# A change to a kernel

A Trainium2 kernel in raw Bass. Each change is traced through the code before it is run; then its result is given, and at the end why.

## The inputs

From the reference program:

~~~python
D_MODEL = 1024
BATCH = 1
SEQ = 256
DEPTH = 1
GRID_W = 64
CTX_LEN = 256
HEAD_DIM = 64
A_HEADS = 4
A_KV_HEADS = 2
A_WIDTH = A_HEADS * HEAD_DIM
A_KV_WIDTH = A_KV_HEADS * HEAD_DIM
HY_WIDTH = 256
HY_ORDER = 2
HY_IN = (HY_ORDER + 1) * HY_WIDTH
HY_BANDS = 16
HY_EMB_DIM = 1 + 2 * HY_BANDS
HY_HIDDEN = 64
HY_FILTER_CH = 2 * HY_ORDER * HY_WIDTH
HY_FAST_DECAY = 0.3
HY_SLOW_DECAY = 1.5
HY_TARGET = 1e-2
D_HEADS = 4
D_VALUE_DIM = 2 * HEAD_DIM
D_WIDTH = D_HEADS * D_VALUE_DIM
D_QK_WIDTH = D_HEADS * 2 * HEAD_DIM
MIX_WIDTH = A_WIDTH + HY_WIDTH + D_WIDTH
IN_SPLITS = (A_WIDTH, A_WIDTH + A_KV_WIDTH, A_WIDTH + 2 * A_KV_WIDTH, A_WIDTH + 2 * A_KV_WIDTH + HY_IN, A_WIDTH + 2 * A_KV_WIDTH + HY_IN + D_QK_WIDTH, A_WIDTH + 2 * A_KV_WIDTH + HY_IN + 2 * D_QK_WIDTH)
IN_WIDTH = A_WIDTH + 2 * A_KV_WIDTH + HY_IN + 2 * D_QK_WIDTH + D_WIDTH
D_FF = 2816
ROPE_THETA = 10000.0
Q_BLOCK = 128
EPS = 1e-6
DEPTH_2 = 2
HEAD_DIM_2 = D_MODEL // 16
SB_HEADS = 6
def setup_inputs(seed=0):
    out = dict(first_inputs(seed))
    for name, value in second_inputs(seed + 1).items():
        if name != "x":
            out[name + "_2"] = value
    return out
def setup_inputs(seed=0):
    import zlib
    import numpy as np
    out = dict(_drawn_inputs(seed))
    spreads = {}
    factors = {'norm1_g': 7.772,
     'norm2_g': 6.061,
     'qn_a': 8.0,
     'kn_a': 8.0,
     'qn_d': 8.0,
     'kn_d': 8.0,
     'lam_q1': 7.451,
     'lam_k1': 8.0,
     'lam_q2': 7.361,
     'lam_k2': 8.0,
     'hy_conv_b': 4.648,
     'hy_fb3': 5.408,
     'hy_freq': 8.0,
     'g_out': 6.52,
     'ffn_conv_b': 8.0,
     'sb_qn_g_2': 8.0,
     'sb_kn_g_2': 8.0,
     'ml_conv_b_2': 4.542,
     'ml_i_b_2': 64.0,
     'sg_vn_g_2': 64.0,
     'sg_b_2': 64.0,
     'out_g_2': 14.049,
     'norm2_g_2': 28.017}
    for name, (base, spread) in spreads.items():
        noise = np.random.default_rng([zlib.crc32(name.encode()), seed]).standard_normal(out[name].shape)
        drawn = base * np.exp(spread * noise) if base else spread * noise
        out[name] = jnp.asarray(drawn.astype(out[name].dtype))
    for name, factor in factors.items():
        out[name] = (out[name] * factor).astype(out[name].dtype)
    return out
~~~

## The kernel

This version passes the check below. Parts that the changes do not touch are left out, as marked.

~~~python
import math
from contextlib import ExitStack
import numpy as np
import concourse.bass as bass
from concourse import mybir
ALU = mybir.AluOpType
ACT = mybir.ActivationFunctionType
F32 = mybir.dt.float32
U32 = mybir.dt.uint32
AX = mybir.AxisListType
P = 128
D = 1024
KC = D // P
T = 256
TB = T // P
HD = 64
# ... lines 17 to 19 left out
X_COLS = A_COLS + 128 + 512
# ... lines 21 to 23 left out
IN_TILES = [(0, 384), (384, 384), (768, 512), (1280, 512), (1792, 256)]
# ... lines 25 to 29 left out
LAYERS = 2
# ... lines 31 to 33 left out
Z_COLS = 2444
# ... lines 35 to 41 left out
WSLOTS = 3
WSIZE = 4096
# ... lines 44 to 56 left out
MAIN = WSLOTS * WSIZE + 4096
# ... lines 58 to 63 left out
def gated_before(m):
    slots = PAIRS_U - 2 - FIRST_GATED
    return min(GBATCHES, max(0, -(-(m - FIRST_GATED) * GBATCHES // slots)))
# ... lines 67 to 79 stand in the diff
C1 = {}
_at = 0
for _name, _n in [("bmod", 48), ("n1g", 8), ("n2g", 8), ("hcw", 18), ("hcb", 6), ("gout", 8),
# ... lines 83 to 88 left out
for _name, _n in [("n1g", 8), ("n2g", 8), ("mcw", 24), ("mcb", 6), ("outg", 8), ("qg", 1), ("kg", 1),
# ... lines 90 to 93 left out
class Jobs:
    def __init__(self, full, free):
        self.full, self.free = full, free
        self.placed = [{} for _ in range(LAYERS + 1)]
# ... lines 98 to 104 left out
    def wait_full(self, eng, name):
        bank, n = self.where[name]
        eng.wait_ge(self.full[bank], n + 1)
    def wait_read(self, eng, name):
        bank, n = self.where[name]
        eng.wait_ge(self.free[bank], n + 1)
class Steps:
    def __init__(self, eng, sem):
        self.eng, self.sem, self.n = eng, sem, 0
    def __call__(self, ins):
        self.wait(self.later(ins))
    def later(self, ins):
        self.n += 1
        ins.then_inc(self.sem, 1)
# ... lines 119 to 121 left out
def build(nc, ins, out):
    ctx = ExitStack()
    with ctx:
# ... lines 125 to 131 left out
        jobs = Jobs(psum_full, psum_free)
        XT = sb("XT", [P, KC, T])
        HT = sb("HT", [P, KC, T])
        arena = sb("arena", [P, ARENA])
        WR = arena[:, 0:WSLOTS * WSIZE].rearrange("p (n c) -> p n c", n=WSLOTS)
        SQF = arena[:, WSLOTS * WSIZE:MAIN]
# ... lines 138 to 151 left out
        rstd = sb("rstd", [P, 2, T])
# ... lines 153 to 207 left out
        AC = view(cc_at + 4096, 2, 512)
# ... lines 209 to 211 left out
        CP2 = take(C2_COLS)
        wa_at = a_at[0]
        Z = take(TB, Z_COLS)
# ... lines 215 to 224 left out
        KEYS = SQF[:, 2048:4096]
# ... lines 226 to 240 left out
        GR = [SQF[:, n * D:(n + 1) * D] for n in range(4)] + [take(D) for _ in range(RING - 4)]
# ... lines 242 to 246 left out
        RC = small[:, 80:82]
# ... lines 248 to 250 left out
        S1 = {n: sem(n) for n in (
            "consts_in", "x_in", "ctx_in", "silu_exp", "y_done", "filters_in", "windows_in", "rows_in", "params_in", "gain_in",
            "silu_c_ready", "x_squared", "ctx_squared", "sq_rooted", "normed", "h_ready", "sine_in",
            "sine_out", "filter_abs", "filter_norm", "lam_dots", "lam_exps", "heads_squared", "heads_mean",
# ... lines 255 to 262 stand in the diff
            "onehot", "g_stored", "w_first", "acts_in", "v_used", "row_acts", "yp_ready",
            "yp_used", "x_done", "rows_used")
        S2 = {n: sem(n) for n in LAYER_NAMES}
# ... lines 266 to 268 left out
        def s(name):
            return S1[name] if name in S1 else S2[name]
        def since(name):
            return now[0] * COUNTS.get(name, 0)
# ... lines 273 to 275 left out
        def begin_layer(layer):
            now[0] = layer
            jobs.stage(layer + 1)
        ctx.enter_context(nc.allow_non_contiguous_dma("layouts"))
        block = ctx.enter_context(nc.Block())
        loads, first_tile = [], []
# ... lines 282 to 289 left out
        def mod_rows(t):
            return SQF[:, 3072 + (t % 2) * 512:3584 + (t % 2) * 512] if t >= MODS_BEFORE_ATTENTION else \
# ... lines 292 to 306 left out
        def _(pe):
# ... lines 308 to 322 left out
            def weights(src, width):
                n = len(loads)
                if callable(src):
                    src = src(now[0])
                tile = {"src": src, "width": width, "n": n, "last": None}
# ... lines 328 to 334 left out
            def square_sums(name, slot, ready=None):
                ps = begin(name)
                for k in range(KC):
                    if ready and k % 2 == 0:
                        pe.wait_ge(ready[0], ready[1] + k // 2 + 1)
                    last = mm(ps[:, 0:T], ONES, SQ[:, slot, k, :], k == 0, k == KC - 1)
                end(last, name)
# ... lines 342 to 362 left out
            def token_job(name, w, lhs, b, c0, width, ready=None, banks=range(8)):
                ps = begin(name, banks)
                for k in range(KC):
                    if ready:
                        pe.wait_ge(ready[0], ready[1] + k + 1)
                    last = mm(ps[:, 0:width], lhs[:, k, b * P:(b + 1) * P], w[:, k, c0:c0 + width],
                              k == 0, k == KC - 1)
                end(last, name)
            def transposes(name, parts, rows=P, banks=range(8)):
                ps = begin(name, banks)
                for j, part in enumerate(parts):
                    last = pe.transpose(ps[0:rows, j * P:(j + 1) * P], part, IDENT)
                end(last, name)
# ... lines 376 to 455 left out
            for t in range(2):
                c0 = X_COLS + 384 * t
# ... lines 458 to 499 left out
            def values(i):
                kind, b, h = ITEMS[i]
                jobs.wait_read(pe, f"pt{i}")
                c, width = ((h // 2) * HD, HD) if kind == "A" else (128 + h * P, P)
# ... lines 504 to 585 left out
            def up(f):
                tile, w = weights(ins["w_up"][f], WSIZE)
                w = w.rearrange("p (k n) -> p k n", k=KC)
                channel_job(f"fa{f}", w, HT, [0, P], range(4), (s("h_ready"), KC + 1) if f == 0 else None)
                used_up.append(tile)
                channel_job(f"fv{f}", w, HT, [2 * P, 3 * P], range(4))
            def down(f):
                tile, w = weights(ins["w_down"][f], 2 * D)
# ... lines 594 to 610 left out
            down(FC // 2 - 1)
            jobs.wait_full(pe, "down3")
            for layer in range(LAYERS):
# ... lines 614 to 620 stand in the diff
                    w = w.rearrange("p (k n) -> p k n", k=KC)
                    for b in range(TB):
# ... lines 623 to 631 stand in the diff
                    for j in range(3):
# ... lines 633 to 638 stand in the diff
                mm(ps[:, 0:MLH], LE, LF[:, 0, :], True, True)
                mm(ps[:, MLH:2 * MLH], ONES, LF[:, 0, :], True, False)
                end(mm(ps[:, MLH:2 * MLH], LE, LF[:, 1, :], False, True), "bc")
                token_tile(0)
# ... lines 643 to 647 left out
                token_tile(1)
# ... lines 649 to 669 left out
                def sb_exponents(h):
                    pe.wait_ge(s("sb_spm"), since("sb_spm") + h + 1)
# ... lines 672 to 676 left out
                def sb_values(h):
                    pe.wait_ge(s("sb_w"), since("sb_w") + h + 1)
# ... lines 679 to 692 left out
                def scores_between():
                    pe.wait_ge(s("sbk_ready"), since("sbk_ready") + 1)
# ... lines 695 to 738 left out
                for g in range(4):
# ... lines 740 to 743 left out
                    open_job(f"lo{g}", g, out_tiles[g // 2][1], HT, [g % 2 * 256, g % 2 * 256 + P], range(4, KC))
                for g in (0, 1):
                    jobs.wait_read(pe, f"y2t{g}")
                for g in range(4):
                    if g % 2 == 1:
                        used_up.append(out_tiles[g // 2][0])
                    close_job(f"lo{g}", out_tiles[g // 2][1], HT, [g % 2 * 256, g % 2 * 256 + P], range(4))
                square_sums("ls2", 0, (s("l_squared"), since("l_squared") + 4))
                pe.wait_ge(s("keys_in"), since("keys_in") + 16)
                def sub_scores(t, b):
# ... lines 754 to 757 left out
                        last = mm(ps[:, j * NK:(j + 1) * NK], QP[:, 4 * t + j, b * P:(b + 1) * P],
                                  KEYS[:, (4 * t + j) * NK:(4 * t + j + 1) * NK], True, True)
# ... lines 760 to 767 stand in the diff
                        if j == 1:
                            used_up.append(tile)
                        channel_job(f"pq{2 * t + j}", w, XG, [j * 256, j * 256 + P],
                                    ready=(s("x_weighted"), since("x_weighted")) if t == 0 and j == 0 else None)
                        if t:
# ... lines 773 to 779 stand in the diff
                    for a in range(2):
                        if a == 1:
                            used_up.append(tile)
                        ps = begin(f"u{2 * q + a}", LOWER)
                        for x in range(2):
                            c = (2 * a + x) * P
                            for k in range(KC):
                                last = mm(ps[:, x * TD:(x + 1) * TD], w[:, k, c:c + P], HT[:, k, 0:TD],
# ... lines 788 to 806 left out
                def expert_values(q):
                    tile, w = weights(lambda layer: ins["peer_v_2"].rearrange("l e d -> (l e) d")[
                        bass.ds(layer * EXPERTS + q * (4 * P), 4 * P), :].rearrange("(a j) d -> j a d", a=4), WSIZE)
# ... lines 810 to 818 left out
                    tile["last"] = (s("v_used"), since("v_used") + q + 1)
# ... lines 820 to 849 left out
        def _(act):
# ... lines 851 to 856 left out
            def copy_out(name, dst, src):
                jobs.wait_full(act, name)
                act.activation(dst, src, ACT.Copy).then_inc(psum_free[jobs.where[name][0]], 1)
            def bank(name):
                return psum[jobs.where[name][0]]
            def free(name):
                return psum_free[jobs.where[name][0]]
            act.wait_ge(s("params_in"), 32)
            act.activation(CE[:, :, :], CS[:, :, :], ACT.Exp, scale=-1.0).then_inc(s("silu_exp"), 1)
            def modulation_row(t):
# ... lines 867 to 869 left out
                act.activation(mod_rows(t), bank(f"modr{t}")[:, :], ACT.Copy).then_inc(free(f"modr{t}"), 1)
# ... lines 871 to 884 left out
            act.activation(SQ[:, 0, :, :], XT[:, :, :], ACT.Square).then_inc(s("x_squared"), 1)
            modulation_row(3)
            act.wait_ge(s("consts_in"), 16)
            root("sq_rooted", rstd[:, 0, :], lambda: jobs.wait_read(act, "ssx"))
# ... lines 889 to 891 left out
            root("sq_rooted", rstd[:, 1, :], lambda: jobs.wait_read(act, "ssc"))
# ... lines 893 to 932 left out
            for g in range(3):
                jobs.wait_full(act, f"ut{g}")
                act.activation(U[:, :, g * 256:(g + 1) * 256],
                               bank(f"ut{g}")[:, :].rearrange("p (b c) -> p b c", b=TB),
                               ACT.Copy).then_inc(free(f"ut{g}"), 1)
# ... lines 938 to 967 left out
            def scaled_out(name, dst, g, col):
                jobs.wait_full(act, name)
                for j in range(2):
                    last = act.activation(dst[:, 2 * g + j, :], bank(name)[:, j * T:(j + 1) * T], ACT.Copy,
                                          scale=col(2 * g + j))
                last.then_inc(free(name), 1)
            for g in (0, 1):
                scaled_out(f"yt{g}", HT, g, lambda c: CP[:, C1["gout"] + c:C1["gout"] + c + 1])
# ... lines 976 to 979 left out
            for g in (2, 3):
                scaled_out(f"yt{g}", HT, g, lambda c: CP[:, C1["gout"] + c:C1["gout"] + c + 1])
            for g in range(4):
                jobs.wait_read(act, f"wo{g}")
                act.activation(SQ[:, 0, 2 * g:2 * g + 2, :], XT[:, 2 * g:2 * g + 2, :], ACT.Square
                               ).then_inc(s("x_squared"), 1)
            root("sq_rooted", rstd[:, 0, :], lambda: jobs.wait_read(act, "ss2"))
            shifted(2, HT, 24)
# ... lines 988 to 992 left out
            for layer in range(LAYERS):
                for g in range(4):
                    jobs.wait_read(act, f"y{g}" if layer else f"down{g}")
                begin_layer(layer)
                def squares(g):
                    act.activation(SQ[:, 0, 2 * g:2 * g + 2, :], XT[:, 2 * g:2 * g + 2, :], ACT.Square
                                   ).then_inc(s("l_squared"), 1)
# ... lines 1000 to 1009 stand in the diff
                steps(act.activation(GA[:, 6:8, 0:MLH], GA[:, 6:8, 0:MLH], ACT.Exp, scale=-1.0))
                act.activation(GA[:, 6:8, 0:MLH], GA[:, 6:8, 0:MLH], ACT.Ln, bias=1.0).then_inc(s("gate_ln"), 1)
                jobs.wait_read(act, "z41")
                act.activation(Z[:, :, MLO0:MLO0 + 384], Z[:, :, MLO0:MLO0 + 384], ACT.Exp,
                               scale=-1.0).then_inc(s("o_exp"), 1)
                act.wait_ge(s("ml_conv"), since("ml_conv") + 1)
                act.activation(SQF[:, 0:1536], MQ.rearrange("p c t -> p (c t)"), ACT.Exp,
                               scale=-1.0).then_inc(s("ml_exp"), 1)
# ... lines 1018 to 1020 left out
                steps(act.activation(Z[:, :, SG0:SG0 + 512], Z[:, :, SG0:SG0 + 512], ACT.Gelu_apprx_tanh))
                act.activation(SQF[:, 3072:3584].rearrange("p (b c) -> p b c", b=TB),
                               Z[:, :, SG0 + 256:SG0 + 512], ACT.Square).then_inc(s("sg_squared"), 1)
# ... lines 1024 to 1027 left out
                act.activation(SQF[:, 1536:3072].rearrange("p (b c) -> p b c", b=TB), Z[:, :, 0:768],
                               ACT.Square).then_inc(s("sbk_squared"), 1)
                root("sbk_rooted", small[:, 0:32], lambda: act.wait_ge(s("sbk_mean"), since("sbk_mean") + 1))
                act.wait_ge(s("ml_d"), since("ml_d") + 1)
                act.activation(ML_W[:, :, :], ML_W[:, :, :], ACT.Exp, scale=-1.0).then_inc(s("ml_w"), 1)
                jobs.wait_read(act, "mt")
# ... lines 1034 to 1040 stand in the diff
                    for j in range(2):
                        c = C2["qg"] if 2 * g + j < 3 else C2["kg"]
                        last = act.activation(QK2[:, 2 * g + j, :], bank(name)[:, j * T:(j + 1) * T], ACT.Copy,
                                              scale=CP2[:, c:c + 1])
                    last.then_inc(free(name), 1)
                z_out(3, [1])
                for h in range(SBH):
                    jobs.wait_full(act, f"sz{h}")
                    last = steps.later(act.activation(SB_W[:, h, :], bank(f"sz{h}")[:, 0:384], ACT.Abs))
                    if h % 3 == 2:
                        steps.wait(last)
                        done = steps.later(act.activation(SB_W[:, h - 2:h + 1, :], SB_W[:, h - 2:h + 1, :],
                                                          ACT.Exp, scale=-1.0))
                steps.wait(done)
                for h in range(0, SBH, 2):
                    act.activation(SB_W[:, h:h + 2, :], SB_W[:, h:h + 2, :], ACT.Ln, bias=1.0
                                   ).then_inc(s("sb_exp"), 1)
                y2_squares = SQF[:, 0:2048].rearrange("p (b c) -> p b c", b=TB)
                act.wait_ge(s("y2_done"), since("y2_done") + 1)
# ... lines 1060 to 1062 left out
                for h in range(SBH):
                    jobs.wait_read(act, f"se{h}")
                    act.activation(SB_W[:, h, :], SB_W[:, h, :], ACT.Exp).then_inc(s("sb_wexp"), 1)
# ... lines 1066 to 1068 left out
                for h in range(SBH):
                    copy_out(f"so{h}", Y2[:, :, h * HD:(h + 1) * HD],
# ... lines 1071 to 1074 left out
                for g in (2, 3):
                    scaled_out(f"y2t{g}", HT, g, lambda c: CP2[:, C2["outg"] + c:C2["outg"] + c + 1])
                act.wait_ge(s("y2_mean"), since("y2_mean") + 2)
                act.activation(y2_stats[:, :, 0:SBH], y2_stats[:, :, 0:SBH], ACT.Sqrt).then_inc(s("y2_rooted"), 1)
                for g in (0, 1):
                    scaled_out(f"y2t{g}", HT, g, lambda c: CP2[:, C2["outg"] + c:C2["outg"] + c + 1])
                act.dma_start(KEYS, ins["peer_keys_2"][bass.ds(layer * P, P), :]).then_inc(s("keys_in"), 16)
# ... lines 1082 to 1084 left out
                root("l_rooted", rstd[:, 0, :], lambda: jobs.wait_read(act, "ls2"))
                def sub_scores(t, b):
                    name = f"sc{b}{t}"
                    jobs.wait_full(act, name)
                    act.activation(SC[:, b, t * 512:(t + 1) * 512], bank(name)[:, :], ACT.Copy,
                                   scale=RC[:, b:b + 1]).then_inc(free(name), 1)
                for t in range(4):
                    for j in range(2):
                        m = 2 * t + j
# ... lines 1094 to 1100 stand in the diff
                sub_scores(3, 0)
                def row_activations(g):
                    act.wait_ge(s("row_summed"), since("row_summed") + POOL_ROWS)
# ... lines 1104 to 1116 left out
                def gate_onehots(n):
                    act.wait_ge(s("onehot_raw"), since("onehot_raw") + n + 1)
                    for x in range(BATCH):
                        at = n * BATCH + x
                        rows = OH[:, 2 * (n % 2), x, :]
                        last = act.activation(rows, rows, ACT.Copy, scale=SELT[:, 2, at:at + 1])
                    last.then_inc(s("onehot"), 1)
                def gates_out(n):
                    jobs.wait_full(act, f"g{n}")
                    i = 2 * pairs_before(n)
                    act.activation(
                        WA[:, i:XTILES, n * BATCH:(n + 1) * BATCH].rearrange("p i t -> p t i"),
                        bank(f"g{n}")[:, :].rearrange("p (x i) -> p x i", x=BATCH)[:, :, i:XTILES], ACT.Copy
                        ).then_inc(s("g_stored"), 1)
                for half in range(2):
                    copy_out(f"xn{half}", XNS[0:ROW_TOKENS, half * 512:(half + 1) * 512],
# ... lines 1133 to 1137 left out
                for m in range(PAIRS_U):
# ... lines 1139 to 1144 left out
                    if m == SELECT_AFTER + 1:
# ... lines 1146 to 1150 left out
                        act.wait_ge(s("gate_moved"), layer * 32 + 16)
# ... lines 1152 to 1162 left out
        def _(dve):
            begin_block()
            steps = Steps(dve, steps_dve)
            def bank(name):
                return psum[jobs.where[name][0]]
            def free(name):
                return psum_free[jobs.where[name][0]]
            def reading(name):
                jobs.wait_full(dve, name)
                return bank(name)
            def col(name, n=0):
                return CP[:, C1[name] + n:C1[name] + n + 1]
            def col2(name, n=0):
                return CP2[:, C2[name] + n:C2[name] + n + 1]
            def mean_square(name, slot):
                ps = reading(name)
                dve.tensor_scalar(rstd[:, slot, :], ps[:, 0:T], 1.0 / D, EPS, ALU.mult, ALU.add
                                  ).then_inc(free(name), 1)
# ... lines 1181 to 1272 left out
            def context_out(t):
                c0, width = IN_TILES[t]
# ... lines 1275 to 1390 left out
            for i in range(len(ITEMS) + 1):
# ... lines 1392 to 1406 left out
                if i == 10:
# ... lines 1408 to 1411 left out
                    dve.sem_inc(s("y_done"), 1)
# ... lines 1413 to 1423 left out
            dve.sem_inc(s("y_done"), 1)
# ... lines 1425 to 1435 left out
            for g in range(4):
                ps = reading(f"wo{g}")
                for j in range(2):
                    m = 2 * g + j
                    last = dve.scalar_tensor_tensor(XT[:, m, :], ps[:, j * T:(j + 1) * T], MOD[:, 16 + m, 0:1],
                                                    XT[:, m, :], ALU.mult, ALU.add)
# ... lines 1442 to 1444 left out
            mean_square("ss2", 0)
            normed_stream(2, HT, XT, 0, 2)
            def conv_gate(f):
                ps = reading(f"fa{f}")
                if f >= 2:
                    dve.wait_ge(s("gelu_a"), f - 1)
                for j in range(2):
                    c = 2 * f + j
                    a, src = AC[:, f % 2, j * T:(j + 1) * T], ps[:, j * T:(j + 1) * T]
                    steps(dve.tensor_scalar(a, src, col("fcw", FC + c), col("fcb", c), ALU.mult, ALU.add))
                    steps(dve.scalar_tensor_tensor(a[:, 1:T], src[:, 0:T - 1], col("fcw", c), a[:, 1:T],
                                                   ALU.mult, ALU.add))
                    last = dve.scalar_tensor_tensor(a[:, 0:T - 1], src[:, 1:T], col("fcw", 2 * FC + c),
# ... lines 1458 to 1462 left out
                dve.sem_inc(s("conv_a"), 1)
            def gate(f):
                ps = reading(f"fv{f}")
                dve.wait_ge(s("gelu_a"), f + 1)
                dve.tensor_tensor(GT[:, f % 2, :], ps[:, :], AG[:, f % 2, :], ALU.mult
# ... lines 1468 to 1473 stand in the diff
                gate(f - 1)
            gate(FC // 2 - 1)
            for n in range(4):
                ps = reading(f"down{n}")
                for j in range(2):
                    m = 2 * n + j
                    last = dve.scalar_tensor_tensor(XT[:, m, :], ps[:, j * T:(j + 1) * T], MOD[:, 40 + m, 0:1],
# ... lines 1481 to 1499 stand in the diff
                jobs.wait_read(dve, "z41")
                dve.tensor_tensor(GA[:, 4:6, 0:12], Z[:, :, IF0:IF0 + 12],
                                  bc(CP2[:, C2["ifb"]:C2["ifb"] + 12].unsqueeze(1), P, TB, 12), ALU.add
# ... lines 1503 to 1520 stand in the diff
                                         ALU.min, ALU.subtract).then_inc(s("gate_lf"), 1)
                dve.wait_ge(s("o_exp"), since("o_exp") + 1)
                o = Z[:, :, MLO0:MLO0 + 384]
                steps(dve.tensor_scalar(o, o, 1.0, None, ALU.add))
                steps(dve.reciprocal(o, o))
                dve.wait_ge(s("ml_exp"), since("ml_exp") + 1)
                e = SQF[:, 0:1536]
                steps(dve.tensor_scalar(e, e, 1.0, None, ALU.add))
                steps(dve.reciprocal(e, e))
# ... lines 1530 to 1533 left out
                ps = reading("bc")
# ... lines 1535 to 1539 left out
                steps(dve.tensor_reduce(small[:, 24:32], heads(SQF[:, 3072:3584], 8), AX.X, ALU.add))
                ps = reading("at")
# ... lines 1542 to 1545 left out
                ps = reading("mt")
                dve.tensor_tensor(GA[:, 10:12, 0:MLH], ps[:, 0:12].rearrange("p (b h) -> p b h", b=TB), BC,
                                  ALU.add).then_inc(free("mt"), 1)
                dve.wait_ge(s("sbk_squared"), since("sbk_squared") + 1)
                steps(dve.tensor_reduce(small[:, 0:24], heads(SQF[:, 1536:3072], 24), AX.X, ALU.add))
                dve.tensor_scalar(small[:, 0:32], small[:, 0:32], 1.0 / HD, EPS, ALU.mult, ALU.add
                                  ).then_inc(s("sbk_mean"), 1)
# ... lines 1553 to 1562 left out
                dve.sem_inc(s("ml_d"), 1)
                dve.wait_ge(s("sbk_rooted"), since("sbk_rooted") + 1)
# ... lines 1565 to 1568 left out
                dve.tensor_tensor(zqk, zqk, bc(st.unsqueeze(3), P, TB, 12, HD), ALU.mult
                                  ).then_inc(s("sbk_ready"), 1)
# ... lines 1571 to 1623 left out
                dve.sem_inc(s("y2_done"), 1)
                for h in range(SBH + 1):
                    if h < SBH:
                        dve.wait_ge(s("sb_exp"), since("sb_exp") + h // 2 + 1)
# ... lines 1628 to 1630 left out
                    if h >= 1:
                        jobs.wait_read(dve, f"sz{h - 1}")
                        diagonal(SB_W[:, h - 1, :], LT).then_inc(s("sb_spm"), 1)
# ... lines 1634 to 1638 left out
                for h in range(SBH + 1):
                    if h < SBH:
                        name = f"se{h}"
                        ps = reading(name)
                        dve.tensor_scalar(SB_W[:, h, :], ps[:, 0:384], 0.0, None, ALU.min).then_inc(free(name), 1)
                    if h >= 1:
                        dve.wait_ge(s("sb_wexp"), since("sb_wexp") + h)
                        diagonal(SB_W[:, h - 1, :], LT).then_inc(s("sb_w"), 1)
                def normalise(part):
                    steps(dve.reciprocal(st[:, :, part], st[:, :, part]))
# ... lines 1649 to 1659 left out
                for g in range(4):
                    ps = reading(f"lo{g}")
                    x = XT[:, 2 * g:2 * g + 2, :]
                    dve.tensor_tensor(x, ps[:, :].rearrange("p (a t) -> p a t", a=2), x, ALU.add
                                      ).then_inc(free(f"lo{g}"), 1)
                    jobs.wait_read(dve, f"lo{g}")
# ... lines 1666 to 1685 stand in the diff
                    for r in range(2):
                        for what in ("max", "index", "replace")[:3 - r]:
# ... lines 1688 to 1742 left out
                def row_dots(first, count):
                    for n in range(first, first + count):
                        g, j = n // TOPK, n % RING
                        if n % TOPK == 0 or n == POOL_ROWS:
                            dve.wait_ge(s("rows_moved"), layer * (16 + RGROUPS * 16) + 16 + max(g + 1, 2) * 16)
                        dve.wait_ge(gathered[j], layer * slot_uses(j) + (n // RING + 1) * 16)
# ... lines 1749 to 1778 left out
                def row_sums(first, count):
                    for n in range(first, first + count):
# ... lines 1781 to 1785 left out
                        dve.wait_ge(gathered[j], layer * slot_uses(j) + (m // RING + 1) * 16)
# ... lines 1787 to 1791 left out
                        if n % TOPK == TOPK - 1:
                            dve.sem_inc(s("yp_ready"), 1)
# ... lines 1794 to 1814 left out
                for m in range(FIRST_GATED, PAIRS_U):
                    if gated_before(m):
                        gate_second(m)
                    for n in range(gated_before(m), gated_before(m + 1)):
# ... lines 1819 to 1821 left out
                        if n == GBATCHES - 1:
                            for last in range(GBATCHES - 4, GBATCHES):
                                jobs.wait_read(dve, f"g{last}")
                            dve.sem_inc(s("w_first"), 1)
# ... lines 1826 to 1829 left out
                dve.wait_ge(s("gate_moved"), layer * 32 + 32)
# ... lines 1831 to 1835 left out
                for g in range(4):
                    ps = reading(f"y{g}")
# ... lines 1838 to 1845 stand in the diff
            begin_block()
            def slot_uses(j):
                return len(range(j, 2 * ROWS, RING)) * 16
            for layer in range(LAYERS):
                begin_layer(layer)
                def move_out(n, src, name):
                    pool.dma_start(bounce[n], src[P - ROW_TOKENS:P, NSEL:2 * NSEL]).then_inc(s(name), 16)
                def move_in(n, dst, name):
                    pool.wait_ge(s(name), layer * 32 + 16)
                    pool.sem_inc(tick, 1)
# ... lines 1856 to 1861 left out
                def gathers(table, first, count):
                    rows = ins[table].rearrange("l e d -> (l e) d")
# ... lines 1864 to 1880 left out
                pool.wait_ge(s("rows_moved"), layer * (16 + RGROUPS * 16) + 16)
                pool.sem_inc(tick, 1)
# ... lines 1883 to 1888 left out
                pool.wait_ge(s("idx_moved"), layer * 32 + 32)
                pool.sem_inc(tick, 1)
                def row_product(n):
                    j = n % RING
                    pool.wait_ge(gathered[j], layer * slot_uses(j) + (n // RING + 1) * 16)
                    pool.sem_inc(tick, 1)
                    pool.tensor_tensor(GR[j], GR[j], XNG[:, 0, :], ALU.mult).then_inc(s("row_product"), 1)
                gathers("peer_u_2", 0, RING)
                pool.wait_ge(s("rows_moved"), layer * (16 + RGROUPS * 16) + 48)
                pool.sem_inc(tick, 1)
# ... lines 1899 to 1911 left out
        def _(sp):
            begin_block()
            def load(dst, src, name):
                sp.dma_start(dst, src).then_inc(s(name), 16)
            def stream(tile, before, src):
# ... lines 1917 to 1919 left out
                dst = WR[:, n % WSLOTS, 0:tile["width"]]
                if len(src.shape) == 3:
                    dst = dst.rearrange("p (a d) -> p a d", a=src.shape[1])
                sp.dma_start(dst, src).then_inc(weights_in[n % WSLOTS], 16)
            load(CS[:, :, :], ins["c"], "params_in")
            load(CP[:, :], ins["cols_1"], "params_in")
            for n, tile in enumerate(loads):
                stream(tile, loads[n - WSLOTS], tile["src"])
                if n == 0:
                    load(FW1[0:33, :], ins["hy_fw1"], "filters_in")
                    load(FW2[0:64, :], ins["hy_fw2"], "filters_in")
                if n == 1:
                    load(XT[:, :, :], ins["x"], "x_in")
                    load(KON[:, :], ins["consts"], "consts_in")
                if n == 2:
                    load(CT[:, :, :], ins["ctx"], "ctx_in")
                if n == 4:
                    load(RP[:, :], ins["rows_1"], "rows_in")
                    load(FW3[0:65, :], ins["hy_fw3"], "windows_in")
                    load(DECAY[:, :, :], ins["decay"], "windows_in")
                    load(DFT[:, :, :, :], ins["dft"], "windows_in")
# ... lines 1941 to 1953 stand in the diff
                        for g in range(4):
                            jobs.wait_full(sp, f"y{g}" if layer else f"down{g}")
                        load(WS.rearrange("p g t -> p (g t)"), ins["sg_w_2"][layer * P:(layer + 1) * P, :],
                             "layer_params_in")
            jobs.stage(LAYERS)
# ... lines 1959 to 1962 left out
def _tiles(w, width):
    k, n = w.shape
    return np.ascontiguousarray(w.reshape(k // P, P, n // width, width).transpose(2, 1, 0, 3)).reshape(
        n // width, P, (k // P) * width)
# ... lines 1967 to 2005 left out
def kernel(**inputs):
# ... lines 2007 to 2029 left out
    cols_2 = [cat([_columns(a["norm1_g_2"][l]), _columns(a["norm2_g_2"][l]), _columns(a["ml_conv_w_2"][l]),
# ... lines 2031 to 2058 left out
    ins = {k: nc.dram_tensor(f"in_{k}", v.shape, mybir.dt.from_np(v.dtype), kind="ExternalInput").ap()
# ... lines 2060 to 2064 left out
~~~

## The check

Each version is built for the chip and then run in the instruction-level simulator with its race detector on. The run must end, and the outputs must be finite and agree with the reference within bounds. A version can fail by a data race, a semaphore race, a deadlock, NaN or inf, wrong values, a read of memory that it has not written, or a refusal by the build. The simulator fills memory that was never written with NaN and refuses most reads of bytes that still belong to an earlier tile.

## Change 1, to the kernel above

~~~diff
--- before.py
+++ after.py
@@ -67,13 +67,13 @@
 def pairs_before(n):
     return next(m for m in range(PAIRS_U + 1) if gated_before(m) > n)
 COUNTS = dict.fromkeys((
-    "gate_in", "y2_done", "l_inverse", "sbk_squared", "sbk_mean", "sbk_rooted", "sbk_ready",
+    "gate_in", "y2_done", "sbk_squared", "sbk_mean", "sbk_rooted", "sbk_ready",
     "ml_conv", "ml_exp", "gate_ln", "gate_lf", "gate_a", "m_ready", "ml_d", "ml_w", "ml_v", "expm", "sg_squared",
     "sg_v", "o_exp", "ws_masked", "best_sub", "best_exp", "gate_ready", "w_first"), 1)
 COUNTS.update(dict.fromkeys(("sb_wexp", "sb_spm", "sb_w", "ml_d0", "ml_p"), 6))
 COUNTS.update(dict.fromkeys(("l_rooted", "ml_ready", "y2_squared", "y2_mean", "y2_rooted", "y2_ready"), 2))
 COUNTS.update(dict.fromkeys(("onehot_raw", "onehot", "g_stored"), GBATCHES))
-COUNTS.update(layer_params_in=32, keys_in=16, l_squared=8, l_normed=KC + 4, x_weighted=KC, column_ready=1, sb_exp=3,
+COUNTS.update(columns_in=16, layer_params_in=16, keys_in=16, l_squared=8, l_normed=4, x_weighted=KC, z_weighted=KC, mq_scaled=6, column_ready=2, l_inverse=2, sb_exp=3,
               idx_ready=4, row_product=POOL_ROWS, row_summed=POOL_ROWS, v_used=XQ, row_acts=RGROUPS,
               acts_in=sum(gated_before(m) > 0 for m in range(PAIRS_U)), yp_ready=RGROUPS, yp_used=RGROUPS - 1,
               rows_used=2 * ROWS - POOL_ROWS)
@@ -255,8 +255,8 @@
             "heads_rooted", "heads_ready", "score_max", "probs_mixed", "yf_ready", "y_squared", "y_mean",
             "y_rooted", "y_ready", "conv_a", "gelu_a", "gated")}
         LAYER_NAMES = (
-            "layer_params_in", "keys_in", "gate_in", "sb_wexp", "y2_done", "l_squared", "l_rooted",
-            "l_normed", "x_weighted", "l_inverse", "column_ready", "sbk_squared", "sbk_mean", "sbk_rooted", "sbk_ready", "sb_exp", "sb_spm", "sb_w",
+            "columns_in", "layer_params_in", "keys_in", "gate_in", "sb_wexp", "y2_done", "l_squared", "l_rooted",
+            "l_normed", "x_weighted", "l_inverse", "column_ready", "z_weighted", "mq_scaled", "sbk_squared", "sbk_mean", "sbk_rooted", "sbk_ready", "sb_exp", "sb_spm", "sb_w",
             "ml_conv", "ml_exp", "ml_ready", "gate_ln", "gate_lf", "gate_a", "m_ready", "ml_d0", "ml_d",
             "ml_w", "ml_p", "ml_v", "expm", "sg_squared", "sg_v", "o_exp", "ws_masked", "y2_squared", "y2_mean",
             "y2_rooted", "y2_ready", "best_sub", "best_exp", "idx_ready", "row_product", "row_summed", "rows_moved", "onehot_raw", "idx_moved", "gate_ready", "gate_moved",
@@ -614,7 +614,9 @@
                 begin_layer(layer)
                 turn.clear()
                 first_tile.append(len(loads))
-                square_sums("ls1", 0, (s("l_squared"), since("l_squared")))
+                def inverse_columns(n):
+                    pe.wait_ge(s("l_inverse"), since("l_inverse") + n)
+                    transposes(f"rc{n}", [rstd[:, 0, b * P:(b + 1) * P] for b in range(TB)])
                 def token_tile(t, between=lambda: None):
                     c0, width = Z_TILES[t]
                     tile, w = layer_weights("w_in_2", KC * c0, KC * width)
@@ -623,9 +625,9 @@
                         if b == TB - 1:
                             between()
                             used_up.append(tile)
-                        token_job(f"z{t}{b}", w, HT, b, 0, width, (s("l_normed"), since("l_normed")) if (t, b) == (4, 0) else None,
+                        token_job(f"z{t}{b}", w, HT, b, 0, width, (s("z_weighted"), since("z_weighted")) if (t, b) == (4, 0) else None,
                                   (6, 7) if (t, b) in ((3, 1), (2, 0), (2, 1)) else range(8))
-                token_tile(4)
+                token_tile(4, between=lambda: square_sums("ls1", 0, (s("l_squared"), since("l_squared"))))
                 for t in range(2):
                     tile, w = layer_weights("w_in_2", KC * (Z_COLS + 384 * t), KC * 384)
                     w = w.rearrange("p (k n) -> p k n", k=KC)
@@ -633,6 +635,8 @@
                         if j == 2:
                             used_up.append(tile)
                         channel_job(f"mq{3 * t + j}", w, HT, [j * P])
+                        if (t, j) == (0, 0):
+                            inverse_columns(1)
                 token_tile(5)
                 pe.wait_ge(s("gate_lf"), since("gate_lf") + 1)
                 ps = begin("bc")
@@ -760,8 +764,7 @@
                     end(last, name)
                 for t in range(4):
                     if t == 1:
-                        pe.wait_ge(s("l_inverse"), since("l_inverse") + 1)
-                        transposes("rc2", [rstd[:, 0, b * P:(b + 1) * P] for b in range(TB)])
+                        inverse_columns(2)
                     tile, w = layer_weights("peer_wq_2", t * WSIZE, WSIZE)
                     w = w.rearrange("p (k n) -> p k n", k=KC)
                     for j in range(2):
@@ -773,7 +776,7 @@
                             sub_scores(t - 1, 1 - j)
                 sub_scores(3, 1)
                 sub_scores(3, 0)
-                pe.wait_ge(s("l_normed"), since("l_normed") + KC + 4)
+                pe.wait_ge(s("l_normed"), since("l_normed") + 4)
                 def expert_scores(q):
                     tile, w = weights(lambda layer: ins["peer_ut_2"][bass.ds(layer * (XQ * P) + q * P, P), :], WSIZE)
                     w = w.rearrange("p (k n) -> p k n", k=KC)
@@ -1000,10 +1003,14 @@
                 def z_out(t, blocks=range(TB)):
                     c0, width = Z_TILES[t]
                     for b in blocks:
-                        copy_out(f"z{t}{b}", Z[:, b, c0:c0 + width], bank(f"z{t}{b}")[:, 0:width])
+                        name = f"z{t}{b}"
+                        jobs.wait_full(act, name)
+                        act.activation(Z[:, b, c0:c0 + width], bank(name)[:, 0:width], ACT.Copy,
+                                       scale=RC[:, b:b + 1]).then_inc(free(name), 1)
                 for g in range(4):
                     squares(g)
                 root("l_rooted", rstd[:, 0, :], lambda: jobs.wait_read(act, "ls1"))
+                act.wait_ge(s("column_ready"), since("column_ready") + 1)
                 z_out(4)
                 act.wait_ge(s("gate_in"), since("gate_in") + 1)
                 steps(act.activation(GA[:, 6:8, 0:MLH], GA[:, 4:6, MLH:2 * MLH], ACT.Abs))
@@ -1034,7 +1041,7 @@
                 act.activation(GA[:, 12:14, 0:MLH], GA[:, 10:12, 0:MLH], ACT.Exp,
                                scale=-1.0).then_inc(s("expm"), 1)
                 z_out(3, [0])
-                act.wait_ge(s("layer_params_in"), since("layer_params_in") + 32)
+                act.wait_ge(s("columns_in"), since("columns_in") + 16)
                 for g in range(3):
                     name = f"sqk{g}"
                     jobs.wait_full(act, name)
@@ -1094,7 +1101,7 @@
                         copy_out(f"pq{m}", QP[:, 2 * m:2 * m + 2, :],
                                  bank(f"pq{m}")[:, :].rearrange("p (a t) -> p a t", a=2))
                         if t == 1 and j == 0:
-                            act.wait_ge(s("column_ready"), since("column_ready") + 1)
+                            act.wait_ge(s("column_ready"), since("column_ready") + 2)
                         if t:
                             sub_scores(t - 1, 1 - j)
                 sub_scores(3, 1)
@@ -1468,6 +1475,11 @@
                                   ).then_inc(s("gated"), 1)
                 dve.wait_ge(s("gated"), f + 1)
                 dve.sem_inc(free(f"fv{f}"), 1)
+            def weighted(layer, g):
+                dve.wait_ge(S2["columns_in"], layer * 16 + 16)
+                for k in (2 * g, 2 * g + 1):
+                    dve.tensor_scalar(HT[:, k, :], XT[:, k, :], col2("n1g", k), None, ALU.mult
+                                      ).then_inc(S2["z_weighted"], 1)
             conv_gate(0)
             for f in range(1, FC // 2):
                 conv_gate(f)
@@ -1481,19 +1493,24 @@
                                                     XT[:, m, :], ALU.mult, ALU.add)
                 last.then_inc(free(f"down{n}"), 1)
                 jobs.wait_read(dve, f"down{n}")
+                weighted(0, n)
             for layer in range(LAYERS):
                 begin_layer(layer)
                 def slot_uses(j):
                     return len(range(j, 2 * ROWS, RING)) * 16
-                def layer_norm(n, gain):
+                def inverse(n):
                     mean_square(f"ls{n}", 0)
                     dve.wait_ge(s("l_rooted"), since("l_rooted") + n)
-                    steps(dve.reciprocal(rstd[:, 0, :], rstd[:, 0, :]))
-                    for k in range(KC):
-                        dve.scalar_tensor_tensor(HT[:, k, :], XT[:, k, :], col2(gain, k), rstd[:, 0, :],
-                                                 ALU.mult, ALU.mult).then_inc(s("l_normed"), 1)
-                dve.wait_ge(s("layer_params_in"), since("layer_params_in") + 32)
-                layer_norm(1, "n1g")
+                    dve.reciprocal(rstd[:, 0, :], rstd[:, 0, :]).then_inc(s("l_inverse"), 1)
+                    dve.wait_ge(s("l_inverse"), since("l_inverse") + n)
+                def inverse_columns(n):
+                    ps = reading(f"rc{n}")
+                    dve.tensor_copy(RC, ps[:, 0:T].rearrange("p (b t) -> p b t", b=TB)[:, :, 0]
+                                    ).then_inc(free(f"rc{n}"), 1)
+                    jobs.wait_read(dve, f"rc{n}")
+                    dve.sem_inc(s("column_ready"), 1)
+                inverse(1)
+                dve.wait_ge(s("layer_params_in"), since("layer_params_in") + 16)
                 dve.tensor_tensor(WS[:, :, :], WS[:, :, :], bc(LE.unsqueeze(1), P, 4, P), ALU.mult
                                   ).then_inc(s("ws_masked"), 1)
                 jobs.wait_read(dve, "z40")
@@ -1503,18 +1520,21 @@
                                   ).then_inc(s("gate_in"), 1)
                 for c in range(6):
                     name = f"mq{c}"
-                    ps = reading(name)
+                    src = SQF[:, 2048 + c % 2 * T:2048 + (c % 2 + 1) * T]
+                    dve.tensor_tensor(src, reading(name)[:, 0:T], rstd[:, 0, :], ALU.mult).then_inc(free(name), 1)
+                    if c == 0:
+                        inverse_columns(1)
+                    jobs.wait_read(dve, name)
                     m = MQ[:, c, :]
-                    steps(dve.tensor_scalar(m, ps[:, 0:T], col2("mcw", 18 + c), col2("mcb", c), ALU.mult, ALU.add))
+                    steps(dve.tensor_scalar(m, src, col2("mcw", 18 + c), col2("mcb", c), ALU.mult, ALU.add))
                     for back in (1, 2, 3):
-                        last = dve.scalar_tensor_tensor(m[:, back:T], ps[:, 0:T - back],
+                        last = dve.scalar_tensor_tensor(m[:, back:T], src[:, 0:T - back],
                                                         col2("mcw", (3 - back) * 6 + c), m[:, back:T],
                                                         ALU.mult, ALU.add)
                         if back < 3:
                             steps(last)
-                    last.then_inc(free(name), 1)
-                for c in range(6):
-                    jobs.wait_read(dve, f"mq{c}")
+                    last.then_inc(s("mq_scaled"), 1)
+                dve.wait_ge(s("mq_scaled"), since("mq_scaled") + 6)
                 dve.sem_inc(s("ml_conv"), 1)
                 dve.wait_ge(s("gate_ln"), since("gate_ln") + 1)
                 dve.scalar_tensor_tensor(LF, GA[:, 4:6, MLH:2 * MLH], 0.0, GA[:, 6:8, 0:MLH],
@@ -1666,20 +1686,13 @@
                     for k in (2 * g, 2 * g + 1):
                         dve.tensor_scalar(XG[:, k, :], XT[:, k, :], col2("n2g", k), None, ALU.mult
                                           ).then_inc(s("x_weighted"), 1)
-                mean_square("ls2", 0)
-                dve.wait_ge(s("l_rooted"), since("l_rooted") + 2)
-                dve.reciprocal(rstd[:, 0, :], rstd[:, 0, :]).then_inc(s("l_inverse"), 1)
-                dve.wait_ge(s("l_inverse"), since("l_inverse") + 1)
+                inverse(2)
                 dve.wait_ge(s("x_weighted"), since("x_weighted") + KC)
                 for g in range(4):
                     dve.tensor_tensor(HT[:, 2 * g:2 * g + 2, :], XG[:, 2 * g:2 * g + 2, :],
                                       bc(rstd[:, 0, :].unsqueeze(1), P, 2, T), ALU.mult
                                       ).then_inc(s("l_normed"), 1)
-                ps = reading("rc2")
-                dve.tensor_copy(RC, ps[:, 0:T].rearrange("p (b t) -> p b t", b=TB)[:, :, 0]
-                                ).then_inc(free("rc2"), 1)
-                jobs.wait_read(dve, "rc2")
-                dve.sem_inc(s("column_ready"), 1)
+                inverse_columns(2)
                 LOW = -3.0e38
                 def top16(lists):
                     done = [0] * len(lists)
@@ -1838,8 +1851,9 @@
                     x = XT[:, 2 * g:2 * g + 2, :]
                     dve.tensor_tensor(x, ps[:, :].rearrange("p (a t) -> p a t", a=2), x, ALU.add
                                       ).then_inc(free(f"y{g}"), 1)
-                for g in range(4):
                     jobs.wait_read(dve, f"y{g}")
+                    if layer + 1 < LAYERS:
+                        weighted(layer + 1, g)
             dve.sem_inc(s("x_done"), 1)
         @block.gpsimd
         def _(pool):
@@ -1941,13 +1955,13 @@
                 if n == 5:
                     load(GAIN, ins["gains_1"], "gain_in")
                 for layer in range(LAYERS):
-                    if n == first_tile[layer] - 3:
+                    if n == first_tile[layer] - 1:
                         if layer == 0:
                             sp.wait_ge(s("gated"), FC // 2)
                         else:
                             sp.wait_ge(s("x_weighted"), since("x_weighted") + KC)
                         now[0] = layer
-                        load(CP2[:, :], ins["cols_2"][layer * P:(layer + 1) * P, :], "layer_params_in")
+                        load(CP2[:, :], ins["cols_2"][layer * P:(layer + 1) * P, :], "columns_in")
                     if n == first_tile[layer] + 1:
                         now[0] = layer
                         jobs.stage(layer)
~~~

### Trace

1. The diff, in order.
 - `COUNTS`: `columns_in=16`, `layer_params_in` 32 to 16, `l_normed` KC + 4 to 4, `z_weighted=KC`, `mq_scaled=6`, `column_ready` 1 to 2, `l_inverse` 1 to 2.
 - `LAYER_NAMES`: three new semaphores.
 - PE: `square_sums("ls1")` moves between z40 and z41; `inverse_columns(n)` transposes `rstd` into jobs rc1 (after mq0) and rc2; z40 waits on `z_weighted`; the expert wait becomes `l_normed` + 4.
 - ACT: `z_out` scales by `RC[:, b:b + 1]`; a wait on `column_ready` + 1 stands before `z_out(4)`; the sqk wait goes to `columns_in`; the later wait is `column_ready` + 2.
 - DVE: `weighted(layer, g)` writes `HT` from `XT` and `CP2`; `layer_norm` becomes `inverse(n)`; `inverse_columns(n)` writes `RC`; mq goes through scratch in `SQF[:, 2048:2560]`; the layer tail calls `weighted(layer + 1, g)`.
 - SP: the `CP2` load moves from `first_tile - 3` to `first_tile - 1`, on `columns_in`.

2. Counts. `columns_in` receives one DMA of 16 per layer; `weighted` waits for 16 and 32. `layer_params_in` keeps only the WS load, 16 per layer. `z_weighted` rises by 2 for each g over 4 groups, so 8 per layer. `l_inverse` and `column_ready` rise once for n = 1 and once for n = 2, so 2. `mq_scaled` rises 6 times. `l_normed` now comes only from the four group writes, so 4. Every constant agrees with its increments.

3. The moved `CP2` load. Could layer 1's DMA overwrite columns still in use? SP waits for `x_weighted` at `since + KC` with `now[0]` at 0, so 8, and these are the `n2g` reads. The printed reads of `mcw`, `ifb`, `qg` and `outg` precede them through the y2t and lo jobs. At layer 0 SP waits for `gated` at 11, as earlier, and DVE reaches `weighted(0, 0)` only after `gate(FC // 2 - 1)`, which gives that eleventh increment. No circular wait arises there.

4. `weighted` writing `HT`. Could PE still be reading `HT` for the FFN up projections? DVE has waited through `reading("down0")` on the full count of down0, which PE gives after all `up` jobs. The Trainium skill's TensorE page states that matmuls start and complete in program order, so those reads are over. At the layer tail, `reading("y0")` stands in the same place after the `u` jobs. `XT` of group g is written by DVE and `jobs.wait_read` on the same job stands before `weighted`, so the read-after-write is covered by a semaphore. With k = 0 to 7, z40 waits for `z_weighted` 1 to 8, in the order DVE issues them.

5. PE's head of layer 0: z40, ls1, z41, mq0, then `pe.wait_ge(l_inverse, 0 + 1)`, rc1, mq1 and so on. ls1 needs `l_squared` from ACT, which needs only down reads. ACT's `root` waits for the read of ls1, which DVE gives in `mean_square`. DVE then waits for `l_rooted` 1, takes the reciprocal and raises `l_inverse` to 1. PE can finish z40, z41, mq0 and rc1. Nothing printed on this stretch closes a cycle among these.

6. ACT's head of layer 0. The lines in order are `squares(g)` four times, `root("l_rooted", ...)`, then the added
 `act.wait_ge(s("column_ready"), since("column_ready") + 1)`
 and then `z_out(4)`. With `since` at 0, ACT stops until `column_ready` is 1. Only after this wait does it issue the two activations that read z40 and z41 and increment `free("z40")` and `free("z41")`.

7. Who raises `column_ready` to 1? The only increment is `dve.sem_inc(s("column_ready"), 1)` inside DVE's `inverse_columns`. Its first call is within `for c in range(6)` at `if c == 0`, after mq0's multiply. What stands before that loop on DVE's queue, in order:
 - `inverse(1)`;
 - `dve.wait_ge(s("layer_params_in"), since("layer_params_in") + 16)` and the WS mask;
 - `jobs.wait_read(dve, "z40")`;
 - `jobs.wait_read(dve, "z41")`;
 - the `GA[:, 4:6, 0:12]` add, which increments `gate_in`;
 - only then the mq loop.

8. Can DVE pass `jobs.wait_read(dve, "z40")` while ACT waits? `wait_read` is `eng.wait_ge(self.free[bank], n + 1)`, where n is the ordinal of z40 on its bank. The increment that takes the count from n to n + 1 is the reader's of z40, and that reader is ACT's activation in `z_out(4)`, behind the wait of step 6. A later job on the same bank could not supply it, since its `begin` and its reader come after z40 is freed. PE does not increment `psum_free` in the printed lines. Thus DVE waits for ACT's z40 read and ACT waits for DVE's `column_ready`.

9. Does the old order explain why this wait used to be harmless? Formerly `z_out(4)` was a plain copy that waited only for PE's full count, so the z40 wait on DVE ended once PE and ACT had worked. The scale from `RC` adds a dependence of ACT on a DVE operation that stands after DVE's own dependence on ACT. DVE's queue is strict FIFO by the Trainium skill's TensorE page, and a wait in its stream is not overtaken. PE having rc1 full in its bank changes nothing, because DVE never reaches `reading("rc1")`.

10. Remaining places, briefly. The SQF scratch at 2048 to 2559 alternates by c; each column's convolution reads follow `jobs.wait_read(dve, name)`, whose increment is the multiply's own. `MQ` is consumed after `mq_scaled` reaches 6. DVE's operands, a PSUM tensor with an SBUF tensor, and a [P, 1] scalar from `CP2`, are legal. `RC` is `small[:, 80:82]`, clear of the `small[:, 0:32]` statistics. What the left-out lines place elsewhere in `SQF` and `small` cannot be judged, and these places lie at or beyond the stop.

11. Weighing. The cycle in layer 0 involves two in-order queues and no timing: ACT is held at `column_ready` ≥ 1, and DVE at the free count of z40. It holds on every schedule. Earlier accesses, `weighted` into `HT` and the `CP2` load, are ordered by steps 3 and 4, so no race is expected ahead of it. The forecast is that the run never leaves the start of the first layer-2 block: a deadlock.

Verdict before the run: it deadlocks (chance of passing: 2 in 100).

### Result

The version deadlocked.

~~~text
DeadlockException: Deadlock detected!
simulate(): machine quiescent with 40 timeline(s) still parked — deadlock:
  Core 0: DVE waits for ACT, ACT waits for DVE.
  Core 0: DVE is stuck at I-10674 (EventSemaphore, just before kernel.py:1518): psum_free0 (Sem108) is 24 and must be >= 25. ACT I-8479 (Activation, kernel.py:1008) would add 1, but comes 1 instruction after I-8478, where ACT is stuck; 54 more instructions 
~~~

## Trying a fix

Steps 6 to 8 found this: DVE at line 1518 needs `psum_free0` (24) at 25, which ACT's I-8479 (line 1008) adds behind the stuck I-8478. The message is cut there. `RC` must be filled before DVE's z40 wait; rc1 needs only `inverse(1)` and PE's work, so its copy can follow `inverse(1)`.

~~~diff
--- before.py
+++ after.py
@@ -1511,4 +1511,5 @@
                     dve.sem_inc(s("column_ready"), 1)
                 inverse(1)
+                inverse_columns(1)
                 dve.wait_ge(s("layer_params_in"), since("layer_params_in") + 16)
                 dve.tensor_tensor(WS[:, :, :], WS[:, :, :], bc(LE.unsqueeze(1), P, 4, P), ALU.mult
@@ -1523,6 +1524,4 @@
                     src = SQF[:, 2048 + c % 2 * T:2048 + (c % 2 + 1) * T]
                     dve.tensor_tensor(src, reading(name)[:, 0:T], rstd[:, 0, :], ALU.mult).then_inc(free(name), 1)
-                    if c == 0:
-                        inverse_columns(1)
                     jobs.wait_read(dve, name)
                     m = MQ[:, c, :]
~~~

`column_ready` now rises before DVE waits for ACT's z40 read. PE reaches rc1 after z40, ls1, z41 and mq0, none of which needs a DVE read of mq0 if rc1 has another bank, as is likely. All counts stay the same. The remaining risk is a hidden race on the `SQF` scratch or on `RC` in left-out lines; slot 0 of the squares probably lies below 2048, so a pass is expected. Chance of passing: 85 in 100.

The patched version passed the check.

The run confirms that no deadlock is left and that outputs agree; it was not run on a chip. The patch cures the fault and keeps the `RC` scale. It puts the `WS` mask behind rc1, hence behind PE's mq0. The z waits have to end behind rc1 in any case, since ACT's reads of z40 and z41 wait for `column_ready`, and mq0's multiply always waited for PE's mq0. By the printed order, a place after the mask, before the z40 wait, should serve too. The forecast's separate bank for rc1 and its slot 0 limit were guesses at left-out lines.

## Why change 1 failed

A wait that stands ahead of the only increment that another engine's wait needs, in both directions, never ends. This comes from the code's order. Before the change, z40's copy needed only PE's full count, so no such pair existed. The Trainium skill's page on TensorE gives ACT and DVE as strict FIFO, so a chip would hang as well; not run.

The trace in hindsight. The forecast was right, by the real cause. Steps 6 to 8 decided it, and they hold.

Step 5 rested partly on left-out lines for bank choice and for the `down` reads, as did step 4's ordering of `HT` behind the `up` and `u` jobs. Step 10's doubt over other users of `SQF` and `small` was left open. The failing run stopped before it could test all of them; the patched version keeps these lines and met the check, which settles them for the simulator only.

To carry over. When a change makes one engine's copy need a value from another engine, list every wait that the producer passes before it signals that value, and check that none of them needs, directly or through another engine, that copy or anything that stands behind it on its engine's queue.
